# A change to a kernel

A Trainium2 kernel in Tile for eight cores. Each change is traced through the code before it is run; then its result is given, and at the end why.

## The inputs

From the reference program:

~~~python
D_MODEL = 1024
BATCH = 1
SEQ = 256
DEPTH = 2
GRID_W = 64
RET_HEADS = 4
RET_DK = 128
RET_DV = 256
NA_HEADS = 16
NA_DH = 64
NA_WIN_ROWS = 8
NA_WIN_COLS = 16
ML_HEADS = 4
ML_DK = 128
ML_DV = 256
ML_CONV_W = 5
CHUNK = 128
D_FF = -(-8 * D_MODEL // (3 * 256)) * 256
ROPE_BASE = 10000.0
EPS = 1e-6
N_BRANCH = 3
RET_QK = RET_HEADS * RET_DK
RET_V = RET_HEADS * RET_DV
NA_W = NA_HEADS * NA_DH
ML_QK = ML_HEADS * ML_DK
ML_V = ML_HEADS * ML_DV
IN_SPLITS = (RET_QK, RET_QK, RET_V, RET_V, NA_W, NA_W, NA_W, ML_QK, ML_QK, ML_V, ML_V, 4 * ML_HEADS, N_BRANCH * D_MODEL)
IN_W = sum(IN_SPLITS)
kernel_name = "hybrid_retention_natten_mlstm_encoder"
_drawn_inputs = setup_float32
def setup_float32(seed: int = 0) -> dict:
    key = jax.random.key(0)
    ks = jax.random.split(key, 24)
    f32 = jnp.float32
    def nrm(k, shape, scale):
        return jax.random.normal(k, shape, f32) * scale
    x = nrm(ks[0], (BATCH, SEQ, D_MODEL), 1.0)
    norm1_g = 1.0 + nrm(ks[1], (DEPTH, D_MODEL), 0.02)
    w_in = nrm(ks[2], (DEPTH, D_MODEL, IN_W), D_MODEL ** -0.5)
    gate_b = nrm(ks[3], (DEPTH, N_BRANCH * D_MODEL), 0.02)
    ret_base = jnp.log(2.0 ** (5.0 + jnp.arange(RET_HEADS, dtype=f32)) - 1.0)
    ret_decay_logit = ret_base[None, None, :] + nrm(ks[4], (DEPTH, 2, RET_HEADS), 0.1)
    na_rpb = nrm(ks[5], (DEPTH, NA_HEADS, 2 * NA_WIN_ROWS - 1, 2 * NA_WIN_COLS - 1), 0.02)
    ml_conv_w = nrm(ks[6], (DEPTH, ML_CONV_W, 2 * ML_QK), ML_CONV_W ** -0.5)
    ml_conv_b = nrm(ks[7], (DEPTH, 2 * ML_QK), 0.02)
    i_bias = nrm(ks[8], (DEPTH, 2, 1, ML_HEADS), 0.1)
    f_bias = jnp.linspace(3.0, 6.0, ML_HEADS, dtype=f32)[None, None, None, :] + nrm(ks[9], (DEPTH, 2, 1, ML_HEADS), 0.1)
    ml_gate_b = jnp.concatenate([i_bias, f_bias], axis=2)
    ml_norm_g = 1.0 + nrm(ks[10], (DEPTH, ML_V), 0.02)
    w_ret_o = nrm(ks[11], (DEPTH, RET_V, D_MODEL), RET_V ** -0.5)
    w_na_o = nrm(ks[12], (DEPTH, NA_W, D_MODEL), NA_W ** -0.5)
    w_ml_o = nrm(ks[13], (DEPTH, ML_V, D_MODEL), ML_V ** -0.5)
    w_out = nrm(ks[14], (DEPTH, D_MODEL, D_MODEL), D_MODEL ** -0.5)
    norm2_g = 1.0 + nrm(ks[15], (DEPTH, D_MODEL), 0.02)
    w_ffn_up = nrm(ks[16], (DEPTH, D_MODEL, 2 * D_FF), D_MODEL ** -0.5)
    w_ffn_down = nrm(ks[17], (DEPTH, D_FF, D_MODEL), D_FF ** -0.5)
    final_g = 1.0 + nrm(ks[18], (D_MODEL,), 0.02)
    return {"x": x, "norm1_g": norm1_g, "w_in": w_in, "gate_b": gate_b, "ret_decay_logit": ret_decay_logit,
            "na_rpb": na_rpb, "ml_conv_w": ml_conv_w, "ml_conv_b": ml_conv_b, "ml_gate_b": ml_gate_b,
            "ml_norm_g": ml_norm_g, "w_ret_o": w_ret_o, "w_na_o": w_na_o, "w_ml_o": w_ml_o, "w_out": w_out,
            "norm2_g": norm2_g, "w_ffn_up": w_ffn_up, "w_ffn_down": w_ffn_down, "final_g": final_g}
def setup_float32(seed=0):
    import zlib
    import numpy as np
    out = dict(_drawn_inputs(seed))
    spreads = {}
    factors = {'gate_b': 8.0,
     'na_rpb': 35.311,
     'ml_conv_b': 7.303,
     'ml_norm_g': 6.225,
     'norm2_g': 2.674,
     'final_g': 8.469}
    for name, (base, spread) in spreads.items():
        noise = np.random.default_rng([zlib.crc32(name.encode()), seed]).standard_normal(out[name].shape)
        drawn = base * np.exp(spread * noise) if base else spread * noise
        out[name] = __import__('jax').numpy.asarray(drawn.astype(out[name].dtype))
    for name, factor in factors.items():
        out[name] = (out[name] * factor).astype(out[name].dtype)
    return out
def setup_inputs():
    return {k: jnp.asarray(v).astype(jnp.bfloat16) for k, v in setup_float32(0).items()}
~~~

## The kernel

This version passes the check below. Parts that the changes do not touch are left out, as marked.

~~~python
import numpy as np
import ml_dtypes
import concourse.bass as bass
from concourse import mybir
BF = mybir.dt.bfloat16
F32 = mybir.dt.float32
ACT = mybir.ActivationFunctionType
ALU = mybir.AluOpType
AX = mybir.AxisListType
CORES = ("core_a", "core_b", "hbm")
DEPTH, T, D = 2, 256, 1024
FF = 352
EPS = 1e-6
BIG = 1.0e30
NF = 24
def input_shard_spec():
    return {
        "na_rpb": (None, CORES, None, None),
        "w_ret_o": (None, None, CORES),
        "w_na_o": (None, None, CORES),
        "w_ml_o": (None, None, CORES),
        "w_out": (None, None, CORES),
        "w_ffn_down": (None, CORES, None),
        "norm2_g": (None, CORES),
        "final_g": (CORES,),
    }
# ... lines 27 to 74 left out
def kernel(tc, ins, outs):
# ... lines 76 to 83 left out
    def order(later, earlier):
        tc.add_manual_dep(later.ins, earlier.ins.name,
                          mybir.DependencyInfo(mybir.DependencyClass.NoSync, mybir.DependencyReason.DATA), reason="order")
    from contextlib import ExitStack
    with ExitStack() as es:
# ... lines 89 to 93 left out
        s1 = es.enter_context(tc.sbuf_pool(name="work1", bufs=1))
        pm = es.enter_context(tc.psum_pool(name="pm", bufs=4))
        pa = es.enter_context(tc.psum_pool(name="pa", bufs=4))
        def mmt(shape, dt=F32, name="mm"):
            return pm.tile(shape, dt, name=name, tag="mm")
        def att(shape, dt=F32, name="at"):
            return pa.tile(shape, dt, name=name, tag="at")
        IB = cp.tile([128, 128], BF, name="IBT")
        d_id = nc.inline_tensor(np.eye(128, dtype=np.float32).astype(ml_dtypes.bfloat16), name="ident")
        nc.sync.dma_start(out=IB[:], in_=d_id[:, :])
        IB = IB[:]
        XTOK = cp.tile([128, 2, D], BF, name="XTOK")
# ... lines 106 to 108 left out
        VN1 = cp.tile([8, 128], BF, name="VN1")
# ... lines 110 to 113 left out
        PCF = cp.tile([128, NF], F32, name="PCF")
        PCB = cp.tile([128, 2048], BF, name="PCB")
        VR = cp.tile([35, 128], BF, name="VR")
        GBR = cp.tile([128, 48], BF, name="GBR")
# ... lines 118 to 126 left out
        JB, RB = PCB[:, 128:256], PCB[:, 256:384]
        WIN, WNEG = PCB[:, 384:448], PCB[:, 448:512]
        MK = PCB[:, 512:768].rearrange("p (d i) -> p d i", d=2)
        CA = PCB[:, 1024:1536].rearrange("p (a t) -> p a t", a=2)
        CS = PCB[:, 1536:2048].rearrange("p (a t) -> p a t", a=2)
        CF = cp.tile([128, 4, 128], F32, name="CF")
        nc.vector.memset(CF[:, 3, :], -1.0)
        IF, NU, NL, NO = (CF[:, i, :] for i in range(4))
        isml, isret, hml, hret = (PCF[:, i:i + 1] for i in range(4))
        hmlq = PCF[:, 16:17]
        ONE = cp.tile([128, 1], BF, name="ONE")
        nc.vector.memset(ONE[:], 1.0)
        LF = cp.tile([128, 2, 4], F32, name="LF")
        nc.vector.memset(LF[:], 0.0)
        FOUR = cp.tile([128, 1], BF, name="FOUR")
        nc.vector.memset(FOUR[:], 4.0)
        ONEF = cp.tile([1, 1], F32, name="ONEF")
        nc.vector.memset(ONEF[:], 1.0)
        NEGC = cp.tile([128, 1], F32, name="NEGC")
        nc.vector.memset(NEGC[:], -3.0e38)
        MH = cp.tile([128, 2], F32, name="MH")
        nc.vector.memset(MH[:], -0.5)
        WZ = cp.tile([128, 512], BF, name="WZ")
        nc.vector.memset(WZ[:], 0.0)
        GFB = cp.tile([128, 128], BF, name="GFB")
        GFF = cp.tile([128, 128], F32, name="GFF")
        PADQ = [ap_.tile([128, 2, T + 4], BF, name=f"PADQ{l}") for l in range(2)]
        for l in range(2):
            nc.vector.memset(PADQ[l][:], 0.0)
        W = []
        pend = []
        def feed(n, after=None):
            for _ in range(n):
                if not pend:
                    return
                for d in pend.pop(0)():
                    if after is not None:
                        tc.add_manual_dep(d.ins, after.ins.name, mybir.DependencyInfo(mybir.DependencyClass.Sync, mybir.DependencyReason.DATA), reason="throttle")
        for l in range(DEPTH):
# ... lines 166 to 168 left out
            def cols(off, n, wl=wl):
                return lambda: wl[:, :, bass.ds(off, n)]
            for name, shape in (("t1", [128, 8, 400]), ("qk", [128, 8, 256]), ("nqk", [128, 8, 256]), ("nb", [128, 2, 6, 64]),
# ... lines 172 to 174 left out
                w[name] = wp.tile(shape, BF, name=f"{name}{l}")
            def add(*parts):
                pend.append(lambda: [nc.sync.dma_start(out=dst, in_=src() if callable(src) else src) for dst, src in parts])
            add((w["t1"][:, :, 384:400], cols(9216, 16)))
            if l == 0:
                feed(1)
                nc.sync.dma_start(out=PCB[:], in_=d_pcb[:, :, :].rearrange("c p f -> p c f")[:, bass.ds(pid, 1), :].rearrange("p c f -> p (c f)"))
                XOT = cp.tile([128, 2, 128], BF, name="XOT")
# ... lines 183 to 205 left out
            add((w["dn"][:, 0:2, :], wd[0:256, :].rearrange("(k p) c -> p k c", p=128)),
                (w["dn"][0:96, 2, :], wd[256:352, :]))
            if l == 0:
                feed(16)
        EVX = ep.tile([128, 8, T], BF, name="EVX")
        EVX2 = ep.tile([128, 8, T], BF, name="EVX2")
        EVNA = ep.tile([128, 8, T], BF, name="EVNA")
        EVRM = [ep.tile([128, 8, 2, 128], BF, name=f"EVRM{i}") for i in range(2)]
        EVM = [ep.tile([128, 8, 128], BF, name=f"EVM{i}") for i in range(2)]
        EVD = [ep.tile([128, 8, 128], BF, name=f"EVD{i}") for i in range(2)]
        EVS2 = [ep.tile([128, 8], F32, name=f"EVS2{i}") for i in range(2)]
        EVS1 = [ep.tile([128, 8], F32, name=f"EVS1{i}") for i in range(2)]
        XT0 = ep.tile([128, 8, T], BF, name="XT0")
        RSC = ap_.tile([128, 2], F32, name="RSC")
        RSB = ap_.tile([128, T], F32, name="RSB")
        RSH2 = ap_.tile([128, 2], F32, name="RSH2")
        RQ2 = ap_.tile([128, 2], F32, name="RQ2")
        VG1 = cp.tile([128, 8], F32, name="VG1")
        VC = cp.tile([128, 35], F32, name="VC")
        SS = cp.tile([128, 2], F32, name="SS")
        GB4 = cp.tile([128, 2, 2, 2], F32, name="GB4")
        gt = cp.tile([128, 8, 4], F32, name="gt")
        gt2 = cp.tile([128, 4, 4], F32, name="gt2")
        gr2 = cp.tile([128, 4], F32, name="gr2")
        VT = cp.tile([128, 24], F32, name="VT")
        VTB = cp.tile([128, 20], BF, name="VTB")
        VH = cp.tile([128, 10], F32, name="VH")
        xo = ap_.tile([128, T], F32, name="xo")
        EPC = cp.tile([128, 2], F32, name="EPC")
        nc.vector.memset(EPC[:, 0:1], D * EPS / 8)
        nc.vector.memset(EPC[:, 1:2], 4 * D * EPS / 8)
        def rpow(dst, src):
            nc.gpsimd.tensor_tensor(out=dst, in0=src, in1=MH[:, 0:dst.shape[1]], op=ALU.pow)
        def stats_reduce(ev):
            s = sp.tile([128, 1], F32, name="ssum")
            nc.vector.tensor_reduce(out=s[:], in_=ev[:], axis=AX.X, op=ALU.add)
            return s[:]
        def build_dg(l, q, eng):
            if q == 0:
                W[l]["dg"] = wp.tile([128, 10, 128], BF, name=f"DG{l}")
            eng.tensor_tensor(out=W[l]["dg"][:, q * 5:q * 5 + 5, :], in0=IB.unsqueeze(1).to_broadcast([128, 5, 128]),
                              in1=VTB[:, q * 10 + l * 5:q * 10 + l * 5 + 5].unsqueeze(2).to_broadcast([128, 5, 128]), op=ALU.mult)
        def build_nb(l):
            eng = nc.gpsimd
            nbv = W[l]["nb"][:].rearrange("p h r c -> p (h r) c")
            eng.tensor_tensor(out=nbv, in0=nbv, in1=WNEG.unsqueeze(1).to_broadcast([128, 12, 64]), op=ALU.add)
        def build_ng(l):
            mo = W[l]["mo"][:].rearrange("p r s c -> p (r s) c")
            nc.gpsimd.tensor_tensor(out=mo, in0=mo, in1=W[l]["ng"][:].unsqueeze(2).to_broadcast([128, 8, 128]), op=ALU.mult)
        def build_w4(l):
            W4 = s1.tile([128, 8, 4], BF, name="W4")
            w4t = s1.tile([128, 8, 4, 4], BF, name="w4t")
            nc.vector.tensor_tensor(out=w4t[:], in0=W[l]["t1"][:, :, 384:400].rearrange("p k (a h) -> p k a h", h=4),
                                    in1=PCF[:, 8:12].unsqueeze(1).unsqueeze(1).to_broadcast([128, 8, 4, 4]), op=ALU.mult)
            with nc.allow_low_precision("one-hot select"):
                nc.vector.tensor_reduce(out=W4[:], in_=w4t[:], axis=AX.X, op=ALU.add)
            W[l]["w4"] = W4
        def warm(n):
            ps = att([128, 512], F32, "warm")
            for _ in range(n):
                nc.tensor.matmul(ps[:], WZ[:, 0:128], WZ[:], start=True, stop=True)
        def table(name, after=None):
            pre = nc.scalar.preload_act_table_set(name)
            if after is not None:
                order(pre, after)
            return pre
# ... lines 272 to 274 left out
        junk = s1.tile([128, D], BF, name="junk", tag="P4")
# ... lines 276 to 303 left out
        nc.vector.tensor_tensor(out=g41, in0=g41, in1=gr2[:].unsqueeze(2), op=ALU.add)
        def setup_conv():
            vps = att([128, 24], BF, "vps")
            nc.tensor.transpose(vps[:], VR[0:24, :], IB[0:24, 0:24])
            nc.vector.tensor_scalar(out=VT[:], in0=vps[:], scalar1=isml, scalar2=None, op0=ALU.mult)
            ctr = VT[:, 0:20].rearrange("p (a k) -> p a k", k=5)[:, :, 2:3]
            nc.vector.tensor_scalar(out=ctr, in0=ctr, scalar1=isret, scalar2=None, op0=ALU.add)
            nc.vector.tensor_copy(VTB[:], VT[:, 0:20])
            build_dg(0, 0, nc.vector)
            build_dg(0, 1, nc.gpsimd)
            nc.vector.tensor_scalar(out=VH[:, 0:4], in0=VT[:, 20:24], scalar1=0.5, scalar2=None, op0=ALU.mult)
            nc.vector.tensor_scalar(out=VT[:, 20:24:2], in0=VT[:, 20:24:2], scalar1=128.0 ** -0.5, scalar2=None, op0=ALU.mult)
        def setup_rest():
            vps = att([128, 35], BF, "vps")
            nc.tensor.transpose(vps[:], VR[:], IB[0:35, 0:35])
            nc.vector.tensor_scalar(out=VH[:, 4:10], in0=vps[:, 24:30], scalar1=0.5, scalar2=None, op0=ALU.mult)
            nc.vector.tensor_scalar(out=VC[:, 30:35], in0=vps[:, 30:35], scalar1=32.0, scalar2=None, op0=ALU.mult)
            xps = att([128, T], BF, "xps")
            for b in range(2):
                nc.tensor.transpose(xps[:, b * 128:(b + 1) * 128], XOT[:, b, :], IB)
            nc.scalar.copy(xo[:], xps[:])
        last_act = None
        outs_sh = [EVNA[:], EVX2[:], EVX[:]] + [t[:] for t in EVRM + EVM + EVD + EVS2 + EVS1]
        with tc.collective(replica_groups=[list(range(8))], shared_outs=outs_sh, sems=30) as cc:
            for l in range(DEPTH):
                w = W[l]
                last = l == DEPTH - 1
                XT = EVX if last else XT0
                sem = list(cc.sems)[l * 15:l * 15 + 15]
                def bcast(dst, src, si, pat="R p f -> S p R f", kind="repeat"):
                    inc = cc.remote_dma_broadcast_einops(dst, src, remote_sem=sem[si], **{kind: pat})
                    cc.wait_inc(sem[si], inc, acquire=[dst])
                RSH = s1.tile([128, 2], F32, name="RSH")
                RSR = s1.tile([128, 2], F32, name="RSR")
                VN = s1.tile([128, 2, 384], BF, name="VN")
                G4 = s1.tile([128, 2, 4], F32, name="G4")
                nab = s1.tile([128, 2, 2], F32, name="nab")
                lg = s1.tile([128, 2, 2], F32, name="lg")
                MB_ = s1.tile([128, 2, T], F32, name="MB_")
                AC_ = s1.tile([128, 2, 2], F32, name="AC_")
                WW = s1.tile([128, 6, 128], BF, name="WW")
                BC_ = s1.tile([128, 2, 2], F32, name="BC_")
                EM = s1.tile([128, 2, 2], F32, name="EM")
                U1 = s1.tile([128, 2, T], BF, name="U1")
                TH = s1.tile([128, 2, T], BF, name="TH")
                QK = s1.tile([128, 2, T], BF, name="QK")
                M2 = s1.tile([128, 2, T], BF, name="M2")
                NQK = s1.tile([128, 3, T], BF, name="NQK")
                RSBM = s1.tile([128, 2, T], F32, name="RSBM")
                P4 = s1.tile([128, 2, 2, T], BF, name="P4", tag="P4")
                SM = s1.tile([128, 2, 2], F32, name="SM")
                MXN = s1.tile([128, 2, 2], F32, name="MXN")
                RI = s1.tile([128, 2, 2], F32, name="RI")
                YNA = s1.tile([128, T], BF, name="YNA")
                GS = s1.tile([128, 2, T], BF, name="GS")
                SW = s1.tile([128, 6, 128], BF, name="SW")
                DN = s1.tile([128, 4], F32, name="DN")
                mv = s1.tile([128, 2, 2], F32, name="mv")
                rv = s1.tile([128, 2], F32, name="rv")
                THM = s1.tile([128, 3, T], BF, name="THM")
                QKP = PADQ[l]
                P = {}
                def proj_t(wt, c0, ps):
                    for k in range(8):
                        nc.tensor.matmul(ps, wt[:, k, c0:c0 + 128], XT[:, k, :], start=(k == 0), stop=(k == 7))
                def gates(b):
                    if b == 0:
                        P["gp"] = att([128, 2, 4], F32, "gp")
                    for k in range(8):
                        nc.tensor.matmul(P["gp"][:, b, :], XT[:, k, b * 128:(b + 1) * 128], w["w4"][:, k, :],
                                         start=(k == 0), stop=(k == 7))
                def t1(b, k0=0, k1=8):
                    if k0 == 0:
                        P["t1", b] = mmt([128, 384], F32, "t1")
                    ps = P["t1", b]
                    for k in range(k0, k1):
                        nc.tensor.matmul(ps[:], XT[:, k, b * 128:(b + 1) * 128], w["t1"][:, k, 0:384],
                                         start=(k == 0), stop=(k == 7))
                def vn(b):
                    nc.scalar.mul(VN[:, b, :], P["t1", b][:], RSC[:, b:b + 1])
                def stats(b):
                    ss = stats_reduce(EVS1[b])
                    if b == 0:
                        rpow(RSC[:, b:b + 1], ss)
                    else:
                        nc.scalar.activation(ss, ss, ACT.Ln)
                        nc.scalar.activation(RSC[:, b:b + 1], ss, ACT.Exp, scale=-0.5)
                def rsb_mm():
                    ps = P["rsb"] = att([128, T], F32, "rsps")
                    for b in range(2):
                        nc.tensor.matmul(ps[:, b * 128:(b + 1) * 128], RSC[:, b:b + 1].to_broadcast([128, 128]), IF, start=True, stop=True)
                def rsb_ev():
                    nc.vector.tensor_copy(RSB[:], P["rsb"][:])
                def small():
                    nc.gpsimd.tensor_scalar(out=RSH[:], in0=RSC[:], scalar1=0.5, scalar2=None, op0=ALU.mult)
                    nc.gpsimd.tensor_scalar(out=RSR[:], in0=RSC[:], scalar1=hret, scalar2=None, op0=ALU.mult)
                def g4(b):
                    nc.vector.scalar_tensor_tensor(out=G4[:, b, :], in0=P["gp"][:, b, :], scalar=RSC[:, b:b + 1],
                                                   in1=GB4[:, l].rearrange("p a b -> p (a b)"), op0=ALU.mult, op1=ALU.add)
                def lf():
                    xg = G4[:].rearrange("p b (d t) -> p b d t", t=2)[:, :, :, 1]
                    nc.vector.scalar_tensor_tensor(out=nab[:], in0=xg, scalar=-1.0, in1=xg, op0=ALU.mult, op1=ALU.min)
                    nc.scalar.activation(lg[:], nab[:], ACT.Exp)
                    e2 = nc.scalar.activation(lg[:], lg[:], ACT.Ln, bias=1.0)
                    table("exp_and_others", e2)
                    nc.vector.scalar_tensor_tensor(out=LF[:, :, 0:2].rearrange("p d b -> p b d"), in0=xg, scalar=0.0, in1=lg[:], op0=ALU.min, op1=ALU.subtract)
                def qk(i):
                    if i == 0:
                        P["qk"] = mmt([128, 2, T], F32, "qk")
                    proj_t(w["qk"], i * 128, P["qk"][:, i, :])
                def qkp():
                    nc.vector.tensor_tensor(out=QKP[:, :, 2:2 + T], in0=P["qk"][:], in1=RSB[:].unsqueeze(1).to_broadcast([128, 2, T]), op=ALU.mult)
                def arow():
                    bcp = att([128, 2, 2], F32, "bcp")
                    bcf = bcp[:].rearrange("p a b -> p (a b)")
                    lff = LF[:].rearrange("p a b -> p (a b)")
                    nc.tensor.matmul(bcf, NU, lff[:, 0:4], start=True, stop=False)
                    nc.tensor.matmul(bcf[:, 2:4], NL, lff[:, 4:6], start=False, stop=False)
                    nc.tensor.matmul(bcf[:, 1:3], NO, lff[:, 0:6:5], start=False, stop=True)
                    nc.vector.tensor_tensor(out=AC_[:], in0=bcp[:], in1=G4[:].rearrange("p b (d t) -> p t d b", t=2)[:, 0], op=ALU.add)
                def arow2():
                    ps = P["arow"] = att([128, 2, T], F32, "arow")
                    for d in range(2):
                        for b in range(2):
                            nc.tensor.matmul(ps[:, d, b * 128:(b + 1) * 128], AC_[:, d, b:b + 1].to_broadcast([128, 128]), IF, start=True, stop=True)
                def scan(d):
                    if d == 0:
                        nc.vector.tensor_tensor_scan(out=MB_[:, 0, :], data0=NEGC[:].to_broadcast([128, T]), data1=P["arow"][:, 0, :], initial=-3.0e38, op0=ALU.max, op1=ALU.max)
                    else:
                        P["scan"] = nc.vector.tensor_tensor_scan(out=MB_[:, 1, ::-1], data0=NEGC[:].to_broadcast([128, T]), data1=P["arow"][:, 1, ::-1], initial=-3.0e38, op0=ALU.max, op1=ALU.max)
                def ard():
                    for o, d, b, sl in ((4, 0, 0, 1), (5, 1, 1, 0)):
                        nc.scalar.activation(WW[:, o, :], MB_[:, d, sl * 128:sl * 128 + 128], ACT.Exp, bias=AC_[:, d, b:b + 1], scale=-1.0)
                    for d in range(2):
                        for b in range(2):
                            nc.scalar.activation(WW[:, d * 2 + b, :], MB_[:, d, b * 128:(b + 1) * 128], ACT.Exp, bias=AC_[:, d, b:b + 1], scale=-1.0)
                def wwx():
                    wv = WW[:, 0:4, :].rearrange("p (d b) i -> p d b i", b=2)
                    nc.vector.tensor_tensor(out=wv, in0=wv, in1=MK.unsqueeze(2).to_broadcast([128, 2, 2, 128]), op=ALU.min)
                def mcp():
                    dgm = s1.tile([128, 4, 128], F32, name="dgm", tag="PTD")
                    nc.gpsimd.tensor_tensor(out=dgm[:], in0=MB_[:].rearrange("p d (b i) -> p (d b) i", i=128),
                                            in1=IF.unsqueeze(1).to_broadcast([128, 4, 128]), op=ALU.mult)
                    P['dgm'] = dgm
                def emx_a():
                    for d in range(2):
                        for b in range(2):
                            nc.scalar.activation(P['dgm'][:, d * 2 + b, :], P['dgm'][:, d * 2 + b, :], ACT.Identity, accum_out=BC_[:, d, b:b + 1])
                def emx():
                    nc.gpsimd.tensor_tensor(out=BC_[:], in0=AC_[:], in1=BC_[:], op=ALU.subtract)
                    nc.gpsimd.tensor_tensor(out=BC_[:], in0=BC_[:], in1=G4[:].rearrange("p b (d t) -> p t d b", t=2)[:, 0], op=ALU.subtract)
                    nc.scalar.activation(EM[:], BC_[:], ACT.Exp)
                def conv():
                    u1 = P["u1"] = mmt([128, 2, T], F32, "u1")
                    for i in range(2):
                        for k in range(5):
                            nc.tensor.matmul(u1[:, i, :], w["dg"][:, i * 5 + k, :], QKP[:, i, k:k + T], start=(k == 0), stop=(k == 4))
                    u2 = P["u2"] = mmt([128, 2, T], F32, "u2")
                    nc.tensor.matmul(u2[:], RB, QKP[:, :, 2:2 + T], start=True, stop=True)
                def th():
                    for i in range(2):
                        ci = l * 2 + i
                        nc.scalar.activation(TH[:, i, :], P["u1"][:, i, :], ACT.Tanh, bias=VH[:, ci:ci + 1], scale=0.5)
                    for i in range(2):
                        ci = l * 2 + i
                        nc.scalar.activation(U1[:, i, :], P["u1"][:, i, :], ACT.Identity, bias=VT[:, 20 + ci:21 + ci], scale=128.0 ** -0.5 if i == 0 else 1.0)
                def qkx():
                    nc.vector.tensor_tensor(out=M2[:], in0=P["u2"][:], in1=CS, op=ALU.mult)
                    nc.vector.scalar_tensor_tensor(out=TH[:], in0=TH[:], scalar=hml, in1=CA, op0=ALU.mult, op1=ALU.add)
                    nc.vector.tensor_tensor(out=TH[:], in0=TH[:], in1=U1[:], op=ALU.mult)
                    nc.vector.tensor_tensor(out=QK[:], in0=TH[:], in1=M2[:], op=ALU.add)
                def stm():
                    st = P["st"] = att([128, 2, T], F32, "st")
                    for jb in range(2):
                        nc.tensor.matmul(st[:, jb, :], QK[:, 1, jb * 128:(jb + 1) * 128], QK[:, 0, :], start=True, stop=True)
                def nqk():
                    ps = P["nqk"] = mmt([128, 2, T], F32, "nqk")
                    for i in range(2):
                        proj_t(w["nqk"], i * 128, ps[:, i, :])
                def rsbm():
                    for h in range(2):
                        nc.scalar.mul(RSBM[:, h, :], P["rsb"][:], PCF[:, 17 + h:18 + h])
                def nqke():
                    nc.vector.tensor_tensor(out=NQK[:, 0:2, :], in0=P["nqk"][:, 0, :].unsqueeze(1).to_broadcast([128, 2, T]), in1=RSBM[:], op=ALU.mult)
                    nc.vector.tensor_tensor(out=NQK[:, 2, :], in0=P["nqk"][:, 1, :], in1=RSB[:], op=ALU.mult)
                def score(h):
                    ps = P["S", h] = att([128, 2, T], F32, "S")
                    for qb in range(2):
                        nc.tensor.matmul(ps[:, qb, :], NQK[:, h, qb * 128:(qb + 1) * 128], NQK[:, 2, :], start=True, stop=False)
                        nc.tensor.matmul(ps[:, qb, :], JB, w["nb"][:, h, 2 - 2 * qb:6 - 2 * qb, :].rearrange("p r c -> p (r c)"),
                                         start=False, stop=True)
                def smax(h):
                    ps = P["S", h]
                    P["mx"] = nc.vector.tensor_reduce(out=MXN[:, h, :], in_=ps[:], axis=AX.X, op=ALU.max, negate=True)
                    for qb in range(2):
                        nc.scalar.activation(P4[:, h, qb, :], ps[:, qb, :], ACT.Exp, bias=MXN[:, h, qb:qb + 1],
                                             accum_out=SM[:, h, qb:qb + 1])
                def sdiv(h):
                    nc.vector.reciprocal(RI[:, h, :], SM[:, h, :])
                    for qb in range(2):
                        nc.vector.tensor_scalar(out=P4[:, h, qb, :], in0=P4[:, h, qb, :], scalar1=RI[:, h, qb:qb + 1],
                                                scalar2=None, op0=ALU.mult)
                def ptr(h):
                    if h == 0:
                        P["PT"] = s1.tile([128, 2, 2, T], BF, name="PT", tag="PTD")
                    pt = P["pt", h] = att([128, 2, T], BF, "pt")
                    for kb in range(2):
                        for qb in range(2):
                            nc.tensor.transpose(pt[:, kb, qb * 128:(qb + 1) * 128], P4[:, h, qb, kb * 128:(kb + 1) * 128], IB)
                    if h == 0:
                        nc.scalar.copy(P["PT"][:, h], pt[:])
                def ptc(h):
                    nc.scalar.copy(P["PT"][:, h], P["pt", h][:])
                def pvm(h):
                    if h == 0:
                        P["pv"] = att([128, T], F32, "pv")
                    for kb in range(2):
                        nc.tensor.matmul(P["pv"][h * 64:(h + 1) * 64, :], VN[:, kb, 256 + h * 64:256 + (h + 1) * 64],
                                         P["PT"][:, h, kb, :], start=(kb == 0), stop=(kb == 1))
                def yna_c():
                    P["yna"] = nc.scalar.copy(YNA[:], P["pv"][:])
                def yna_b():
                    bcast(EVNA[:], YNA[:], 0)
                def gproj(b):
                    ps = P["g", b] = mmt([128, T], F32, "gp")
                    for k in range(8):
                        nc.tensor.matmul(ps[:], XT[:, k, b * 128:(b + 1) * 128], w["g"][:, k, :], start=(k == 0), stop=(k == 7))
                def gate(b):
                    ps = P["g", b]
                    tg = sp.tile([128, T], BF, name="tg")
                    nc.scalar.activation(tg[:], ps[:], ACT.Tanh, scale=RSH[:, b:b + 1])
                    gg = sp.tile([128, T], BF, name="gg")
                    nc.scalar.activation(gg[:], ps[:], ACT.Identity, scale=RSR[:, b:b + 1], bias=hml)
                    P["tg", b], P["gg", b] = tg, gg
                def gsx(b):
                    nc.vector.scalar_tensor_tensor(out=GS[:, b, :], in0=P["tg", b][:], scalar=1.0, in1=P["gg", b][:], op0=ALU.add, op1=ALU.mult)
                def swx():
                    st = P["st"]
                    std = bass.AP(st[:].tensor, st[:].offset, [list(st[:].ap[0]), [384, 2], [1, 128]])
                    nc.vector.tensor_tensor(out=SW[:, 4:6, :], in0=st[:].rearrange("p a (b c) -> p (a b) c", c=128)[:, 1:3, :], in1=WW[:, 4:6, :], op=ALU.mult)
                    for d in range(2):
                        nc.vector.tensor_tensor(out=SW[:, d * 2:d * 2 + 2, :], in0=std, in1=WW[:, d * 2:d * 2 + 2, :], op=ALU.mult)
                TERMS = {(0, 0): [(0, 0)], (0, 1): [(0, 4), (1, 1)], (1, 0): [(0, 2), (1, 5)], (1, 1): [(1, 3)]}
                def denm():
                    den = P["den"] = att([128, 4], F32, "den")
                    for ib in range(2):
                        for d in range(2):
                            tt = TERMS[(d, ib)]
                            for n_, (jb, o) in enumerate(tt):
                                nc.tensor.matmul(den[:, d * 2 + ib:d * 2 + ib + 1], SW[:, o, :], ONE[:], start=(n_ == 0), stop=(n_ == len(tt) - 1))
                def numm(ib):
                    nm = P["num", ib] = mmt([128, 2, T], F32, "num")
                    for d in range(2):
                        tt = TERMS[(d, ib)]
                        for n_, (jb, o) in enumerate(tt):
                            nc.tensor.matmul(nm[:, d, :], SW[:, o, :], VN[:, jb, 0:256], start=(n_ == 0), stop=(n_ == len(tt) - 1))
                def dnx():
                    den = P["den"]
                    nc.vector.scalar_tensor_tensor(out=DN[:], in0=den[:], scalar=-1.0, in1=EM[:].rearrange("p a b -> p (a b)"), op0=ALU.mult, op1=ALU.max)
                    nc.vector.tensor_tensor(out=DN[:], in0=den[:], in1=DN[:], op=ALU.max)
                    nc.vector.reciprocal(DN[:], DN[:])
                    nc.vector.tensor_scalar(out=DN[:], in0=DN[:], scalar1=isml, scalar2=isret, op0=ALU.mult, op1=ALU.add)
                def hha(ib):
                    hh = P["hh", ib] = sp.tile([128, T], F32, name="hh")
                    nc.scalar.mul(hh[:], P["num", ib][:, 0, :], DN[:, ib:ib + 1])
                def hhx(ib):
                    nm, hh = P["num", ib], P["hh", ib]
                    nc.vector.scalar_tensor_tensor(out=hh[:], in0=nm[:, 1, :], scalar=DN[:, 2 + ib:3 + ib], in1=hh[:],
                                                   op0=ALU.mult, op1=ALU.add)
                    bs = sp.tile([128, 6], F32, name="bs")
                    nc.vector.bn_stats(out=bs[:], in_=hh[:])
                    nc.vector.bn_aggr(out=mv[:, ib, :], in_=bs[:])
                def rvx(ib):
                    nc.vector.tensor_scalar(out=rv[:, ib:ib + 1], in0=mv[:, ib, 1:2], scalar1=EPS, scalar2=None, op0=ALU.add)
                    nc.gpsimd.tensor_tensor(out=rv[:, ib:ib + 1], in0=rv[:, ib:ib + 1], in1=MH[:, 0:1], op=ALU.pow)
                def rvd(ib):
                    dg = P["dgr", ib] = sp.tile([128, 128], BF, name="dgr")
                    nc.vector.tensor_scalar(out=dg[:], in0=IB, scalar1=rv[:, ib:ib + 1], scalar2=None, op0=ALU.mult)
                def lnx(ib):
                    hn = P["hn", ib] = sp.tile([128, T], BF, name="hn")
                    nc.vector.scalar_tensor_tensor(out=hn[:], in0=P["hh", ib][:], scalar=mv[:, ib, 0:1], in1=GS[:, ib, :], op0=ALU.subtract, op1=ALU.mult)
                def lny(ib):
                    yp = att([128, 2, 128], F32, "yp")
                    for s in range(2):
                        nc.tensor.matmul(yp[:, s, :], P["hn", ib][:].rearrange("p (c s) -> p s c", s=2)[:, s, :], P["dgr", ib][:], start=True, stop=True)
                    YT = sp.tile([128, 2, 128], BF, name="YT")
                    P["yt"] = nc.scalar.copy(YT[:], yp[:])
                    bcast(EVRM[ib][:].rearrange("p r s t -> p r (s t)"), YT[:].rearrange("p s t -> p (s t)"), 1 + ib)
                def mixm(b):
                    ps = P["mix", b] = mmt([128, T], F32, "mix")
                    proj_t(w["mix"], b * 128, ps[:])
                def mixe(b):
                    ms = sp.tile([128, T], BF, name="ms")
                    nc.vector.tensor_tensor(out=ms[:], in0=P["mix", b][:], in1=RSB[:], op=ALU.mult)
                    ci = 4 + l * 3 + b
                    nc.scalar.activation(THM[:, b, :], ms[:], ACT.Tanh, bias=VH[:, ci:ci + 1], scale=0.5)
                if not last:
                    gates(0)
                    gates(1)
                    nc.gpsimd.tensor_copy(CF[:, 1:3, :], PCB[:, 768:1024].rearrange("p (a b) -> p a b", a=2))
                    setup_conv()
                    rsb_mm()
                    g4(0)
                    g4(1)
                    lf()
                    rsb_ev()
                    small()
                    gq.dma_start(out=VR[24:30, :], in_=ins["gate_b"].rearrange("l (b c) -> (l b) c", b=3)[:, bass.ds(pid * 128, 128)])
                    gq.dma_start(out=VR[30:32, :], in_=ins["norm1_g"][:, bass.ds(pid * 128, 128)])
                    gq.dma_start(out=VR[32:34, :], in_=ins["norm2_g"][:, :])
                    gq.dma_start(out=VR[34:35, :], in_=ins["final_g"].rearrange("(a c) -> a c", a=1))
                    gq.dma_start(out=GFB[:], in_=ins["final_g"][:].partition_broadcast(128))
                    warm(3)
                    qk(0)
                    qk(1)
                    arow()
                    rsbm()
                    qkp()
                    conv()
                    arow2()
                else:
                    table("natural_log_exp_and_others", last_act)
                    stats(0)
                    gates(0)
                    warm(5)
# ... lines 629 to 637 left out
                    qk(1)
                    arow()
                    rsbm()
                    qkp()
                    conv()
                    arow2()
                scan(0)
                scan(1)
                if last:
                    feed(10, P["scan"])
                th()
                ard()
                mcp()
                nqk()
                build_nb(l)
                if last:
                    nc.gpsimd.tensor_scalar(out=GFF[:], in0=GFB[:], scalar1=32.0, scalar2=None, op0=ALU.mult)
                qkx()
                nqke()
                t1(0)
                wwx()
                score(0)
                score(1)
                stm()
                emx_a()
                vn(0)
                t1(1)
                smax(0)
                smax(1)
                swx()
                denm()
                sdiv(0)
                emx()
                vn(1)
                sdiv(1)
                dnx()
                gproj(0)
                numm(0)
                numm(1)
                ptr(0)
                gate(0)
                hha(0)
                ptr(1)
                ptc(1)
                hha(1)
                hhx(0)
                rvx(0)
                gsx(0)
                hhx(1)
                gproj(1)
                pvm(0)
                pvm(1)
                yna_c()
                yna_b()
                rvx(1)
                rvd(0)
                lnx(0)
                if not last:
                    setup_rest()
                    feed(2, P["yna"])
                gate(1)
                mixm(0)
                lny(0)
                gsx(1)
# ... lines 702 to 705 left out
                build_ng(l)
                mixm(2)
                if not last:
                    feed(2, P["yt"])
                mixe(0)
                mixe(1)
                mixe(2)
# ... lines 713 to 718 left out
                for hf in range(2):
# ... lines 720 to 725 left out
                    zz = sp.tile([128, 3, 128], BF, name="zz")
                    nc.vector.scalar_tensor_tensor(out=zz[:], in0=THM[:, :, hf * 128:(hf + 1) * 128], scalar=1.0, in1=z[:], op0=ALU.add, op1=ALU.mult)
                    mg = sp.tile([128, 128], BF, name="mg")
                    nc.vector.tensor_tensor(out=mg[:], in0=zz[:, 0, :], in1=zz[:, 1, :], op=ALU.add)
                    mgi = nc.vector.tensor_tensor(out=mg[:], in0=mg[:], in1=zz[:, 2, :], op=ALU.add)
                    bcast(EVM[hf][:], mg[:], 3 + hf)
                warm(7)
                def push_q(hf):
                    tsl = slice(hf * 128, hf * 128 + 128)
                    sq = P["sq", hf] = sp.tile([128, 128], BF, name="sq")
                    nc.scalar.activation(sq[:], xo[:, tsl], ACT.Square)
                def push_s(hf, dsts, ssi, ec):
                    sq = P["sq", hf]
                    sps = att([128, 1], F32, "sps")
                    nc.tensor.matmul(sps[:], sq[:], (FOUR if ec else ONE)[:], start=True, stop=True)
                    sv = sp.tile([128, 1], F32, name="sv")
                    nc.scalar.activation(sv[:], sps[:], ACT.Identity, bias=EPC[:, ec:ec + 1])
                    bcast(dsts[:].unsqueeze(2), sv[:], ssi)
                def push_x(hf, gcol, dst, si):
                    tsl = slice(hf * 128, hf * 128 + 128)
                    xg_ = sp.tile([128, 128], BF, name="xgm")
                    P["xg"] = nc.vector.tensor_scalar(out=xg_[:], in0=xo[:, tsl], scalar1=gcol, scalar2=None, op0=ALU.mult)
                    bcast(dst, xg_[:], si)
                    push_q(hf)
# ... lines 750 to 760 left out
                A = {}
                def fstats(hf):
                    rpow(RSH2[:, hf:hf + 1], stats_reduce(EVS2[hf]))
                    nc.gpsimd.tensor_tensor(out=RQ2[:, hf:hf + 1], in0=RSH2[:, hf:hf + 1], in1=RSH2[:, hf:hf + 1], op=ALU.mult)
                def fup(hf, au):
                    ps = A[hf, au] = mmt([128, FF], F32, "up")
                    for k in range(8):
                        nc.tensor.matmul(ps[:], EVX2[:, k, hf * 128:(hf + 1) * 128], w["up"][:, k, au * FF:(au + 1) * FF], start=(k == 0), stop=(k == 7))
                def fa(hf):
                    ta = A[hf, "ta"] = sp.tile([128, FF], BF, name="ta")
                    ti = nc.scalar.activation(ta[:], A[hf, 0][:], ACT.Tanh, scale=RSH2[:, hf:hf + 1])
                    nc.vector.scalar_tensor_tensor(out=ta[:], in0=ta[:], scalar=1.0, in1=A[hf, 0][:], op0=ALU.add, op1=ALU.mult)
                    return ti
                def fu(hf):
                    ac = A[hf, "ac"] = sp.tile([128, FF], BF, name="ac")
                    nc.vector.scalar_tensor_tensor(out=ac[:], in0=A[hf, 1][:], scalar=RQ2[:, hf:hf + 1], in1=A[hf, "ta"][:], op0=ALU.mult, op1=ALU.mult)
                def ft(hf):
                    ac = A[hf, "ac"]
                    at3 = att([128, 3, 128], BF, "at3")
                    for m in range(3):
                        n = 128 if m < 2 else 96
                        nc.tensor.transpose(at3[0:n, m, :], ac[:, m * 128:m * 128 + n], IB)
                    act = A[hf, "act"] = sp.tile([128, 3, 128], BF, name="act")
                    nc.vector.tensor_copy(act[:, 0:2, :], at3[:, 0:2, :])
                    nc.scalar.copy(act[0:96, 2, :], at3[0:96, 2, :])
                def fdown(hf, s4):
                    act = A[hf, "act"]
                    if s4 == 0:
                        A[hf, "DM"] = sp.tile([128, 8, 128], BF, name="DM")
                    DM = A[hf, "DM"]
# ... lines 791 to 812 left out
                ft(0)
                last_act = fa(1)
                fup(1, 1)
                fu(1)
                fdown(0, 0)
                ft(1)
                fdown(0, 1)
                feed(1, P["dm"])
                fdown(1, 0)
                fdown(1, 1)
                if last:
# ... lines 824 to 826 left out
                    XOK = s1.tile([128, 2, 128], F32, name="XOK")
                    nc.scalar.copy(XOK[:], xkp[:])
                else:
                    warm(4)
                for hf in range(2):
                    tsl = slice(hf * 128, hf * 128 + 128)
                    ps = mmt([128, 128], F32, "xs")
                    if not last:
                        for r in range(8):
                            nc.tensor.matmul(ps[:], EVD[hf][:, r, :], IB, start=(r == 0), stop=(r == 7))
# ... lines 837 to 841 left out
                    else:
                        for r in range(8):
                            nc.tensor.matmul(ps[:], IB, EVD[hf][:, r, :], start=(r == 0), stop=(r == 7))
                        xk = sp.tile([128, 128], F32, name="xk")
                        nc.vector.scalar_tensor_tensor(out=xk[:], in0=ps[:], scalar=2.0, in1=XOK[:, hf, :], op0=ALU.mult, op1=ALU.add)
                        sqk = sp.tile([128, 128], BF, name="sqk")
                        sv = sp.tile([128, 1], F32, name="sv")
                        nc.scalar.activation(sqk[:], xk[:], ACT.Square, accum_out=sv[:])
                        xt = sp.tile([128, 128], BF, name="xt")
                        nc.vector.tensor_tensor(out=xt[:], in0=xk[:], in1=GFF[:], op=ALU.mult)
# ... lines 852 to 856 left out
                else:
                    for hf in range(2):
                        rpow(RSC[:, hf:hf + 1], stats_reduce(EVS1[hf]))
                    for hf in range(2):
                        ob = sp.tile([128, D], BF, name="ob")
# ... lines 862 to 864 left out
~~~

## The check

Each version is built for the chip and then run in the instruction-level simulator with its race detector on. The run must end, and the outputs must be finite and agree with the reference within bounds. A version can fail by a data race, a semaphore race, a deadlock, NaN or inf, wrong values, a read of memory that it has not written, or a refusal by the build. The simulator fills memory that was never written with NaN and refuses most reads of bytes that still belong to an earlier tile. Tile gives a tile its slot at its first write; tiles of one tag take their slots in the order in which the code first writes them, while other ready work may be reordered; a deadlock over slots is found when the kernel is built.

## Change 1, to the kernel above

~~~diff
--- before.py
+++ after.py
@@ -206,7 +206,7 @@
             add((w["dn"][:, 0:2, :], wd[0:256, :].rearrange("(k p) c -> p k c", p=128)),
                 (w["dn"][0:96, 2, :], wd[256:352, :]))
             if l == 0:
-                feed(16)
+                feed(17)
         EVX = ep.tile([128, 8, T], BF, name="EVX")
         EVX2 = ep.tile([128, 8, T], BF, name="EVX2")
         EVNA = ep.tile([128, 8, T], BF, name="EVNA")
@@ -420,6 +420,9 @@
                     nc.tensor.matmul(bcf, NU, lff[:, 0:4], start=True, stop=False)
                     nc.tensor.matmul(bcf[:, 2:4], NL, lff[:, 4:6], start=False, stop=False)
                     nc.tensor.matmul(bcf[:, 1:3], NO, lff[:, 0:6:5], start=False, stop=True)
+                    P["bcp"] = bcp
+                def acx():
+                    bcp = P["bcp"]
                     nc.vector.tensor_tensor(out=AC_[:], in0=bcp[:], in1=G4[:].rearrange("p b (d t) -> p t d b", t=2)[:, 0], op=ALU.add)
                 def arow2():
                     ps = P["arow"] = att([128, 2, T], F32, "arow")
@@ -440,18 +443,21 @@
                 def wwx():
                     wv = WW[:, 0:4, :].rearrange("p (d b) i -> p d b i", b=2)
                     nc.vector.tensor_tensor(out=wv, in0=wv, in1=MK.unsqueeze(2).to_broadcast([128, 2, 2, 128]), op=ALU.min)
+                def bcx():
+                    nc.gpsimd.tensor_tensor(out=BC_[:], in0=AC_[:], in1=G4[:].rearrange("p b (d t) -> p t d b", t=2)[:, 0], op=ALU.subtract)
                 def mcp():
                     dgm = s1.tile([128, 4, 128], F32, name="dgm", tag="PTD")
                     nc.gpsimd.tensor_tensor(out=dgm[:], in0=MB_[:].rearrange("p d (b i) -> p (d b) i", i=128),
                                             in1=IF.unsqueeze(1).to_broadcast([128, 4, 128]), op=ALU.mult)
+                    for n in (64, 32):
+                        nc.gpsimd.tensor_tensor(out=dgm[:, :, 0:n], in0=dgm[:, :, 0:n], in1=dgm[:, :, n:2 * n], op=ALU.add)
                     P['dgm'] = dgm
-                def emx_a():
-                    for d in range(2):
-                        for b in range(2):
-                            nc.scalar.activation(P['dgm'][:, d * 2 + b, :], P['dgm'][:, d * 2 + b, :], ACT.Identity, accum_out=BC_[:, d, b:b + 1])
                 def emx():
-                    nc.gpsimd.tensor_tensor(out=BC_[:], in0=AC_[:], in1=BC_[:], op=ALU.subtract)
-                    nc.gpsimd.tensor_tensor(out=BC_[:], in0=BC_[:], in1=G4[:].rearrange("p b (d t) -> p t d b", t=2)[:, 0], op=ALU.subtract)
+                    mc = s1.tile([128, 4], F32, name="mc")
+                    nc.vector.tensor_reduce(out=mc[:], in_=P['dgm'][:, :, 0:32], axis=AX.X, op=ALU.add)
+                    bcf = BC_[:].rearrange("p d b -> p (d b)")
+                    nc.vector.tensor_tensor(out=bcf, in0=bcf, in1=mc[:], op=ALU.subtract)
+                def emx2():
                     nc.scalar.activation(EM[:], BC_[:], ACT.Exp)
                 def conv():
                     u1 = P["u1"] = mmt([128, 2, T], F32, "u1")
@@ -513,7 +519,7 @@
                     if h == 0:
                         nc.scalar.copy(P["PT"][:, h], pt[:])
                 def ptc(h):
-                    nc.scalar.copy(P["PT"][:, h], P["pt", h][:])
+                    nc.vector.tensor_copy(P["PT"][:, h], P["pt", h][:])
                 def pvm(h):
                     if h == 0:
                         P["pv"] = att([128, T], F32, "pv")
@@ -601,12 +607,12 @@
                     gates(0)
                     gates(1)
                     nc.gpsimd.tensor_copy(CF[:, 1:3, :], PCB[:, 768:1024].rearrange("p (a b) -> p a b", a=2))
-                    setup_conv()
                     rsb_mm()
                     g4(0)
                     g4(1)
                     lf()
                     rsb_ev()
+                    setup_conv()
                     small()
                     gq.dma_start(out=VR[24:30, :], in_=ins["gate_b"].rearrange("l (b c) -> (l b) c", b=3)[:, bass.ds(pid * 128, 128)])
                     gq.dma_start(out=VR[30:32, :], in_=ins["norm1_g"][:, bass.ds(pid * 128, 128)])
@@ -615,14 +621,14 @@
                     gq.dma_start(out=GFB[:], in_=ins["final_g"][:].partition_broadcast(128))
                     warm(3)
                     qk(0)
+                    arow()
+                    acx()
+                    arow2()
                     qk(1)
-                    arow()
                     rsbm()
                     qkp()
                     conv()
-                    arow2()
                 else:
-                    table("natural_log_exp_and_others", last_act)
                     stats(0)
                     gates(0)
                     warm(5)
@@ -639,63 +645,67 @@
                     arow()
                     rsbm()
                     qkp()
+                    acx()
                     conv()
                     arow2()
-                scan(0)
-                scan(1)
+                if not last:
+                    scan(0)
+                    scan(1)
+                build_nb(l)
+                bcx()
+                th()
+                nqk()
+                qkx()
                 if last:
-                    feed(10, P["scan"])
-                th()
-                ard()
+                    scan(0)
+                    scan(1)
+                    feed(11, P["scan"])
                 mcp()
-                nqk()
-                build_nb(l)
+                nqke()
                 if last:
                     nc.gpsimd.tensor_scalar(out=GFF[:], in0=GFB[:], scalar1=32.0, scalar2=None, op0=ALU.mult)
-                qkx()
-                nqke()
+                ard()
                 t1(0)
                 wwx()
                 score(0)
                 score(1)
                 stm()
-                emx_a()
                 vn(0)
                 t1(1)
                 smax(0)
                 smax(1)
+                emx()
                 swx()
                 denm()
+                vn(1)
+                emx2()
                 sdiv(0)
-                emx()
-                vn(1)
-                sdiv(1)
-                dnx()
                 gproj(0)
                 numm(0)
                 numm(1)
+                gate(0)
+                dnx()
+                sdiv(1)
+                hha(0)
                 ptr(0)
-                gate(0)
-                hha(0)
-                ptr(1)
-                ptc(1)
                 hha(1)
                 hhx(0)
-                rvx(0)
+                ptr(1)
                 gsx(0)
                 hhx(1)
                 gproj(1)
                 pvm(0)
+                ptc(1)
                 pvm(1)
                 yna_c()
                 yna_b()
+                rvx(0)
                 rvx(1)
                 rvd(0)
                 lnx(0)
+                gate(1)
                 if not last:
                     setup_rest()
-                    feed(2, P["yna"])
-                gate(1)
                 mixm(0)
                 lny(0)
                 gsx(1)
@@ -706,7 +716,7 @@
                 build_ng(l)
                 mixm(2)
                 if not last:
-                    feed(2, P["yt"])
+                    feed(1, P["yt"])
                 mixe(0)
                 mixe(1)
                 mixe(2)
@@ -730,6 +740,8 @@
                     mgi = nc.vector.tensor_tensor(out=mg[:], in0=mg[:], in1=zz[:, 2, :], op=ALU.add)
                     bcast(EVM[hf][:], mg[:], 3 + hf)
                 warm(7)
+                if not last:
+                    feed(1, mgi)
                 def push_q(hf):
                     tsl = slice(hf * 128, hf * 128 + 128)
                     sq = P["sq", hf] = sp.tile([128, 128], BF, name="sq")
@@ -828,6 +840,7 @@
                     nc.scalar.copy(XOK[:], xkp[:])
                 else:
                     warm(4)
+                    table("natural_log_exp_and_others", last_act)
                 for hf in range(2):
                     tsl = slice(hf * 128, hf * 128 + 128)
                     ps = mmt([128, 128], F32, "xs")
~~~

### Trace

1. Hunks in order.
   - `feed(16)` becomes `feed(17)`: weight DMAs popped at setup.
   - `arow` stores `P["bcp"]` (tag "at"); the vector add into `AC_` becomes `acx`.
   - New `bcx` writes `BC_` on gpsimd. `mcp` folds `dgm` 128→64→32. `emx_a` goes. `emx` reduces into a new s1 tile `mc` and subtracts on vector. `emx2` does the Exp.
   - `ptc` moves from scalar to vector.
   - Layer 0: `setup_conv` goes after `rsb_ev`; `arow`, `acx`, `arow2` go before `qk(1)`.
   - Layer 1: the table preload leaves the branch head; `acx` follows `qkp`.
   - Common body: `build_nb`, `bcx`, `th`, `nqk`, `qkx` move up. In layer 1 the scans and the feed (10→11) come after them. `sdiv`, `dnx`, `gate`, `ptr`, `ptc`, `rvx` move.
   - `feed(2, P["yna"])` goes, `feed(2, P["yt"])` becomes 1, and `feed(1, mgi)` is new.
   - The table preload lands after `warm(4)` in layer 0.

2. Arithmetic of the EM path. Old: (AC_ − diag) − G4i. New: `bcx` gives AC_ − G4i, then `emx` subtracts `mc`. With n=64, `dgm[:, :, 0:64] += dgm[:, :, 64:128]`; with n=32, columns 0:32 += 32:64. The reduce over 0:32 then covers all 128 columns. Each row of `dgm` has one nonzero value, because `mcp` multiplies by `IF`, so no precision is lost. `mc` has order (d b), as does `BC_` rearranged "p d b -> p (d b)". The output of each fold equals in0 exactly, and in1 is a disjoint range. Values agree to rounding.

3. Operands. The fold and `bcx` on gpsimd touch only SBUF tiles (`dgm`, `AC_`, `G4`, `BC_`). The Trainium skill's PSUM page forbids GpSimd any PSUM operand; none appears. `acx` reads PSUM `bcp` on vector with SBUF G4, so one PSUM input. `ptc` reads one bf16 PSUM tile on vector and writes SBUF, which is legal. `mc` is fp32, so its reduction is not low precision. `mc` adds 16 bytes before padding.

4. Consecutive gpsimd folds: can a core read stale data? Each fold works along the free dimension of its own partitions, and Tile orders the write and read of `dgm`. Closed by the shared tile.

5. First writes before reads. `AC_`: `acx` precedes `arow2` and `bcx` in both branches. `BC_`: `bcx`, then `emx`, then `emx2`. `EM`: `emx2` precedes `dnx`. `DN`: `dnx` precedes `hha(0)`. `P4` half 0: `sdiv(0)` precedes `ptr(0)`; half 1: `sdiv(1)` precedes `ptr(1)`. `PT[:,1]`: `ptc(1)` precedes `pvm(1)`; `pvm(0)` reads only `PT[:,0]`, written in `ptr(0)`. `rv`: `rvx(0)` precedes `rvd(0)`. `GS`: `gsx(0)` precedes `lnx(0)`, and `gate(1)` precedes `gsx(1)`.

6. Tag "PTD", bufs=1: `dgm`, then `PT`. The last reader of `dgm` is the reduce in `emx`, before `ptr(0)` writes `PT`. Layer 1's `dgm` waits for `pvm` of layer 0. There is no cycle.

7. Tag "at", four slots, layer 0: gp, rsps, vps, warm, bcp, arow. `rsbm`, the last reader of rsps, now stands after `arow2`. Can `arow2` wait for a slot that only later code frees? gp is freed by `g4`, vps by the vector reads in `setup_conv`, and warm has no reader, so slots come free without rsps. Even a strict rotation would only wait for `rsbm`, which needs rsps and `PCF` and nothing from `arow2`. No cycle.

8. Tag "at", later: S0, S1, st, den, pt0, pt1, pv. pt0, pt1 and pv each need a free slot; the score tiles are released by `smax` and st by `swx`, all ahead of them in code order. `ptc(1)` now follows `pvm(0)`, yet pv does not need pt1's slot. In layer 0, vps, xps and yp follow, with readers already behind them. Clear.

9. Tag "mm": qk, u1, u2, nqk, t1(0), t1(1), g0, num0, num1, g1. qk is released by `qkp`, u1 by `th`, u2 by `qkx`, nqk by `nqke`, t1(0) by `vn(0)`, t1(1) by `vn(1)`. Each release precedes, in code order, the first write of the tile four places later. Good.

10. `setup_conv` moved: it reads `VR[0:24]`, and the later gq DMAs write rows 24 to 35. `conv`, which needs `dg`, is still after it. `setup_rest` still follows those DMAs.

11. Table preload: now in layer 0, ordered after `last_act`, the Tanh of `fa(1)`. Later printed ACT work is Square and Identity, then `stats(1)`, whose Ln and Exp share `natural_log_exp_and_others`. `lf` still preloads `exp_and_others` after `e2`. The ScalarE page says the back end puts a load before every activation that needs one, so wrong values do not follow.

12. Feed count. Printed feeds changed: before 16+2+2+10 = 30; after 17+1+1+11 = 30. The total is kept provided the setup call finds a 17th entry; an exhausted `pend` makes `feed` return, and that pop would be lost. The adds for one layer are mostly in left-out lines 183 to 205, and further feeds may be left out too, so this cannot be counted here.

13. Layer 1 order against the feed. Before, `feed(10, P["scan"])` preceded `nqk` and `build_nb`. Now `build_nb` and `nqk` stand before `feed(11, P["scan"])`. Are `W[1]["nb"]` and `W[1]["nqk"]` popped by then? If either were among the last eleven entries, its reader would come before its writer and meet unwritten memory. `pend` is first in, first out; the printed lines show the gate columns of `t1` added first and `dn` last. The shapes list runs t1, qk, nqk, nb ahead of the later names, which suggests an early place, but a shapes list is not the add order. Cumulative printed pops before this feed fall by one. The deciding adds are left out.

14. The new waits: the DMA from `feed(1, mgi)` waits for a vector add already in the same layer. The layer 1 feed waits for `scan(1)`, which needs `P["arow"]`, made by `AC_` and `IF`. On the printed lines, neither producer needs the DMA that waits for it. `mgi` is bound on the last trip of the hf loop, so the name exists.

15. Weighing. Every printed read has its writer before it, slots turn over, and the EM arithmetic is equal. The riskiest new access is `build_nb(1)`, with `nqk` beside it, before the feed. The closest support is the FIFO `pend.pop(0)`, with the unchanged feed total in step 12 for completeness; neither closes it fully. If that fails, the first symptom is a read of unwritten weights. The forecast is a pass, with that reservation.

Verdict before the run: it passes the check (chance of passing: 70 in 100).

### Result

The version passed the check.

## Why change 1 passed

A near version read memory that it had not written, or went out of bounds:

~~~text
concourse.bass_interp.WorkerFailure: Worker process crashed during simulation: 1 (exit code 1), 2 (exit code 1), 3 (exit code 1), 4 (exit code 1), 5 (exit code 1), 6 (exit code 1), 7 (exit code 1), 8 (exit code 1)
Worker 1 raised RuntimeError: Attempt to read data for sbuf tensor dn1_214 (id: 51) accessed memory that's uninitialized
(The other workers' errors are in this exception's `raised`, and on stderr.)
~~~

From that version to this one:

~~~diff
--- before.py
+++ after.py
@@ -660,5 +660,5 @@
                     scan(0)
                     scan(1)
-                    feed(10, P["scan"])
+                    feed(11, P["scan"])
                 mcp()
                 nqke()
~~~

The likeliest break is the count of weight loads popped by `feed`. Each call takes the oldest entries of `pend`, and the last printed `add` of each layer is `dn`, so the final entry should be layer 1's `dn`.

Pops asked for before layer 1's first `fdown`, in the printed lines: previously 1 + 16 + 2 + 2 + 1 (the layer 0 `feed(1, P["dm"])`) + 10 = 32. Now 1 + 17 + 1 + 1 + 1 + 11 = 32. The line that keeps it is `feed(11, P["scan"])`, since 21 pops precede it instead of 22.

The near version has `feed(10, P["scan"])`, which makes 31. Its message names a read of uninitialised `dn1_214`, the tile `dn1`. The remaining entry likely goes to layer 1's own `feed(1, P["dm"])`, which stands after `fdown(0, 0)` and `fdown(0, 1)`: the load is issued after its readers, so Tile has no earlier write to make them wait for. The rule comes from the code's order and the message.

The early `nqk` and `build_nb(l)` read weights that earlier pops had loaded, since this run passed. Left-out lines may hold further feeds; the two versions differ only in this call.

The trace in hindsight. Step 12 decided it: the changed feeds sum to 30 both before and after. Step 12 left the total open because adds are left out, yet equal sums with `dn` added last in the printed lines already support it. Step 13 put the risk on `nb` and `nqk`, and rested on left-out adds; the near run shows that the tile left short is `dn1`. The result settles that layer 1's `nb` and `nqk` are loaded before they are read. It does not settle whether a 17th entry exists at setup: if it did not, one pop would be lost there, and the run would still pass if the kernel before the change had one pop to spare. It also agrees with step 11 in the simulator; the cost of the table loads on a chip was not measured.

To carry over. When loads queued in a list are popped at several places, add up the pops that precede each tile's first reader, and check the last-queued tile first, because one pop too few leaves that one unwritten.
